# A change to a kernel

A Trainium2 kernel in raw Bass. Each change is traced through the code before it is run; then its result is given, and at the end why.

## The inputs

From the reference program:

~~~python
D_MODEL = 1024
BATCH = 1
SEQ = 256
DEPTH = 2
N_A_LAYERS = DEPTH // 2
N_B_LAYERS = DEPTH - N_A_LAYERS
MLSTM_HEADS = 4
MLSTM_INNER = 2 * D_MODEL
MLSTM_HEAD_DIM = MLSTM_INNER // MLSTM_HEADS
CONV_WIDTH = 4
MLSTM_CHUNK = 128
ATTN_HEADS = 16
ATTN_HEAD_DIM = D_MODEL // ATTN_HEADS
MOBA_BLOCK = 256
MOBA_TOPK = 3
MOBA_QCHUNK = 32
N_EXPERTS = 16
N_GROUPS = 4
EXPERTS_PER_GROUP = N_EXPERTS // N_GROUPS
MOE_TOPK = 2
D_FF_EXPERT = 512
MOE_ROW_BLOCK = 256
DEEPNORM_ALPHA = (2.0 * DEPTH) ** 0.25
DEEPNORM_BETA = (8.0 * DEPTH) ** -0.25
LN_EPS = 1e-5
N_MOD_PER_LAYER = 6
D_FF = 2816
FFN_RESID = 0.5
EPS = 1e-6
GM_WIDTH = 512
GM_GROUPS = 4
GM_GROUP_DIM = GM_WIDTH // GM_GROUPS
GM_CHUNK = 128
MLA_HEADS = 8
MLA_Q_RANK = 384
MLA_KV_RANK = 256
MLA_NOPE = 64
MLA_ROPE = 32
MLA_QK_DIM = MLA_NOPE + MLA_ROPE
MLA_V = 64
MLA_WIDTH = MLA_HEADS * MLA_V
ROPE_THETA = 10000.0
Q_BLOCK = 128
SSD_HEADS = 8
SSD_HEAD_DIM = 64
SSD_INNER = SSD_HEADS * SSD_HEAD_DIM
SSD_GROUPS = 2
def setup_inputs(seed=0):
    out = dict(first_inputs(seed))
    for name, value in second_inputs(seed + 1).items():
        if name != "x":
            out[name + "_2"] = value
    return out
def setup_inputs(seed=0):
    import zlib
    import numpy as np
    out = dict(_drawn_inputs(seed))
    spreads = {}
    factors = {'a_gn_g': 8.0,
     'a_skip': 8.0,
     'gm_v_norm_2': 7.39,
     'mla_q_norm_2': 8.0,
     'mla_kv_norm_2': 5.56,
     'mla_q_gain_2': 8.0,
     'mla_k_gain_2': 8.0,
     'ssd_conv_b_2': 3.019}
    for name, (base, spread) in spreads.items():
        noise = np.random.default_rng([zlib.crc32(name.encode()), seed]).standard_normal(out[name].shape)
        drawn = base * np.exp(spread * noise) if base else spread * noise
        out[name] = __import__('jax').numpy.asarray(drawn.astype(out[name].dtype))
    for name, factor in factors.items():
        out[name] = (out[name] * factor).astype(out[name].dtype)
    return out
~~~

## The kernel

This version passes the check below. Parts that the changes do not touch are left out, as marked.

~~~python
from contextlib import ExitStack
import numpy as np
import concourse.bass as bass
from concourse import mybir
F32 = mybir.dt.float32
F32R = mybir.dt.float32r
I32 = mybir.dt.int32
ALU = mybir.AluOpType
ACT = mybir.ActivationFunctionType
AX = mybir.AxisListType
P = 128
T = 256
TT = T // P
D = 1024
DC = D // P
DEPTH = 2
# ... lines 17 to 33 left out
FF = 2816
# ... lines 35 to 55 left out
WSLOTS = 4
# ... lines 57 to 64 left out
HB = 128
SLOTS = 64
PAIRS = NE // 2
# ... lines 68 to 71 left out
BODY = 4
STEPS = FF // HB
WBUFS = 3
# ... lines 75 to 85 left out
class Signal:
    def __init__(self, sem):
        self.sem, self.seen = sem, {}
    def upto(self, who, n=1):
        self.seen[who] = self.seen.get(who, 0) + n
        return self.seen[who]
def build(nc, A, out):
    ctx = ExitStack()
    with ctx:
        def sb(name, shape, dt=F32):
            return ctx.enter_context(nc.sbuf_tensor(name, shape, dt))
# ... lines 97 to 102 stand in the diff
            pass
        x_hi = sb("x_hi", [P, DC, T])
        with nc.sbuf_tensor("ada_parts", [P, DC * T], F32) as ada_parts:
            pass
        x_lo = sb("x_lo", [P, DC, T])
        with nc.sbuf_tensor("SQ", [P, DC, T], F32) as SQ:
# ... lines 109 to 111 left out
        ident = sb("ident", [P, P])
# ... lines 113 to 138 left out
        eps_rms = sb("eps_rms", [P, 1])
        one_c = sb("one_c", [P, 1])
        nrm = sb("nrm", [P, 2, T])
        sm = sb("sm", [P, 540])
        with nc.sbuf_tensor("arena", [P, 18904], F32) as arena:
            pass
        with ExitStack() as overlay:
            def part(name, shape):
                return overlay.enter_context(nc.sbuf_tensor(name, shape, F32))
# ... lines 148 to 151 left out
        with ExitStack() as overlay:
            wt_mix = [part(name, [P, 2, DC * P]) for name in ("wx_hi", "wx_lo")]
        with ExitStack() as overlay:
            part("before_w_in", [P, 12336])
# ... lines 156 to 163 stand in the diff
        sg = sb("sg", [P, 2, T])
        bank = [ctx.enter_context(nc.psum_tensor(f"bank{i}", [P, 512], F32)) for i in range(4)]
        yacc = [ctx.enter_context(nc.psum_tensor(f"yacc{i}", [P, 512], F32)) for i in range(4)]
        def ysum(m):
            return yacc[m // 2][:, (m % 2) * T:(m % 2 + 1) * T]
        def view(off, *shape, parts=P):
            n = int(np.prod(shape))
            v = arena[0:parts, off:off + n]
            if len(shape) == 2:
                return v.rearrange("p (a b) -> p a b", a=shape[0])
            if len(shape) == 3:
                return v.rearrange("p (a b c) -> p a b c", a=shape[0], b=shape[1])
            return v
        col = {}
        for t, rows in enumerate(TABLE):
# ... lines 179 to 182 left out
        def vec(name, i):
            t, r = col[name]
            return pcol[:, t, r + i:r + i + 1]
# ... lines 186 to 192 left out
        bank_full = [sem(f"bank_full{i}") for i in range(4)]
        bank_drained = [sem(f"bank_drained{i}") for i in range(4)]
# ... lines 195 to 198 left out
        out_landed = sem("out_landed")
# ... lines 200 to 206 left out
        x_ready = Signal(sem("x_ready"))
        sum_ready = Signal(sem("sum_ready"))
        centered = Signal(sem("centered"))
        squared = Signal(sem("squared"))
# ... lines 211 to 223 left out
        hsq_ready = Signal(sem("hsq_ready"))
        router_exp = Signal(sem("router_exp"))
# ... lines 226 to 234 stand in the diff
        y0_summed = sem("y0_summed")
        y1_summed = sem("y1_summed")
        sum_done = sem("sum_done")
        part_scattered = sem("part_scattered")
        normed = Signal(sem("normed"))
        wt_hi_ready, wt_lo_ready = sem("wt_hi_ready"), sem("wt_lo_ready")
        x_hi_ready, x_lo_ready = Signal(sem("x_hi_ready")), Signal(sem("x_lo_ready"))
# ... lines 242 to 250 left out
        down_done = Signal(sem("down_done"))
# ... lines 252 to 275 left out
        uses = {}
        freed = []
        tags = []
        def bank_of(name):
            return bank[uses[name] % 4]
        def full(name):
            k = uses[name]
            return bank_full[k % 4], k // 4 + 1
        def drained(name):
            k = uses[name]
            return bank_drained[k % 4], k // 4 + 1
# ... lines 287 to 295 left out
        def pair_drained(l, i, odd, step):
            b, n = pair_use(l, i, odd, step)
            return bank_drained[b], n + 1
        def pair_bank(l, i, odd, step):
            return bank[pair_use(l, i, odd, step)[0]]
        def pair_drain_sem(l, i, odd, step):
            return bank_drained[pair_use(l, i, odd, step)[0]]
# ... lines 303 to 309 left out
                pair(PAIRS // 2 - 1, odd)
# ... lines 311 to 321 stand in the diff
            tiles = [(f"m{l}.{tag}{m}", f"m{l}.{unit}", DC, cols, m % 4)
                     for tag, unit, cols, ms in (("cq", "cq", QR, range(3)), ("ckv", "ckv", KVR + ROPE, range(2)),
                                                 ("xbc", "xbc0", 512, range(4)), ("xbc", "xbc1", 512 + SH, range(4, 8)),
                                                 ("u", "u", GMW, range(4)), ("z", "z", SI, range(4))) for m in ms]
            split[f"mix{l}"] = first, tiles
            first += len(tiles)
            tiles = []
# ... lines 329 to 335 stand in the diff
        xin = view(512, TT, D)
# ... lines 337 to 393 left out
        Ph = [view(O2 + 3072 + 512 * i, TT, T) for i in range(2)]
# ... lines 395 to 401 stand in the diff
            mm = nc.tensor.matmul
            def fill(name):
                k = len(uses)
                uses[name] = k
                if k >= 4:
                    pe.wait_ge(bank_drained[k % 4], k // 4)
                return bank[k % 4]
            def filled(name, ins):
                ins.then_inc(bank_full[uses[name] % 4], 1)
# ... lines 411 to 427 left out
            def part_product(phase, q, hi, lo, fresh=False):
                first, tiles = split[phase]
                name, _, n, _, _ = tiles[q]
                b = fill(name)
                for i, (w, x) in enumerate(((0, hi), (1, hi), (0, lo))):
                    if i < 2:
                        pe.wait_ge((wt_hi_ready, wt_lo_ready)[i], first + q + 1)
                    w = part_tile(w, phase, q)
                    for k in range(n):
                        if fresh and i != 1:
                            ready = x_lo_ready if i else x_hi_ready
                            pe.wait_ge(ready.sem, ready.upto("pe"))
# ... lines 440 to 445 stand in the diff
                b = fill(name)
                for k in range(n):
                    if fresh is not None:
                        pe.wait_ge(fresh.sem, fresh.upto("pe"))
                    if moved is not None:
                        pe.wait_ge(*drained(f"{moved}{k}"))
                    last = mm(b[:, 0:T], ones[:, :], src[:, k, :], start=(k == 0), stop=(k == n - 1))
                filled(name, last)
# ... lines 454 to 601 left out
                head_out(h)
# ... lines 603 to 642 stand in the diff
                    down(0, j, first=(j == 0))
                with pe.Fori(1, turns) as i:
                    for j in range(BODY):
                        up(i, j + 1)
                        down(i, j)
                for j in range(rest):
# ... lines 649 to 656 stand in the diff
            def routing(l):
                b = fill(f"logits{l}")
# ... lines 659 to 883 left out
            layer_norm("ln10")
# ... lines 885 to 894 stand in the diff
                def token_major(name, i, w, src, n):
                    b = fill(name)
                    for k in range(w.shape[1]):
# ... lines 898 to 1015 left out
                for n in range(NB):
                    for hf in range(2):
                        weights(f"{t}g{n}.{hf}", wait=False)
# ... lines 1019 to 1025 left out
                    for m in range(DC):
                        part_product(f"merge{l}", q, y_hi, y_lo)
                        q += 1
                for hf in range(2):
# ... lines 1030 to 1046 stand in the diff
        def _(act):
            f = nc.scalar.activation
            def evac(name, dst, src=None, func=ACT.Copy, last=True, **kw):
                act.wait_ge(*full(name))
                ins = f(dst, bank_of(name)[0:dst.shape[0], 0:T] if src is None else src, func, **kw)
                if last:
                    ins.then_inc(drain_sem(name), 1)
            for t, rows in enumerate(TABLE):
# ... lines 1055 to 1059 left out
                if t == 0:
# ... lines 1061 to 1063 left out
                    f(cT[:, :, :], pcol[:, t_c, r_c:r_c + DC].unsqueeze(2).broadcast_to([P, DC, 32]), ACT.Silu).then_inc(c_ready, 1)
# ... lines 1065 to 1069 left out
            def conv_silu(m, dst, bias, n):
                act.wait_ge(conv_summed.sem, conv_summed.upto("act"))
                f(dst[:, m, :], dst[:, m, :], ACT.Silu, bias=vec(bias, n)).then_inc(conv_ready.sem, 1)
            def high(phase, q):
                first, tiles = split[phase]
                if q >= len(tiles):
                    return
                u = tags.index(tiles[q][1])
# ... lines 1078 to 1084 stand in the diff
                f(x_hi[:, k, :].bitcast(F32R), H[:, k, :], ACT.Copy).then_inc(x_hi_ready.sem, 1)
            for q in range(WBUFS):
                high("w_in", q)
# ... lines 1088 to 1136 left out
            def squares(fresh, moved=None):
                for k in range(DC):
                    if moved is None:
                        act.wait_ge(fresh.sem, fresh.upto("act"))
                    else:
                        act.wait_ge(*drained(f"{moved}{k}"))
                    f(SQ[:, k, :], X[:, k, :], ACT.Square).then_inc(squared.sem, 1)
            def layer_norm(tag, outs):
                squares(centered)
                evac(f"{tag}.var", nrm[:, 0, :], func=ACT.Sqrt, scale=1.0 / D, bias=eps_ln[:, :])
                for n, (dst, ready) in enumerate(outs):
                    for k in range(DC):
# ... lines 1149 to 1157 stand in the diff
                for n in range(2 * TT):
                    i, half = divmod(n, 2)
                    evac(f"ht{l}.{n}", Htok[:, i, :, half * (P // 2):(half + 1) * (P // 2)],
                         bank_of(f"ht{l}.{n}")[:, :].rearrange("p (c k) -> p k c", k=DC))
            def moe(l):
# ... lines 1163 to 1177 left out
                with act.If(flag > 0):
                    act.wait_ge(over_filled[l], 1)
                    f(gT, bank[0][0:NE, 0:T], ACT.Copy).then_inc(over_moved[l], 1)
# ... lines 1181 to 1183 left out
                            .then_inc(over_moved[l], 1)
                    with act.Fori(0, NE) as e:
# ... lines 1186 to 1192 stand in the diff
                    act.wait_ge(w_landed[u % WSLOTS], i * 48 + 48 * (u // WSLOTS + 1))
# ... lines 1194 to 1217 stand in the diff
                    step(0, j)
                with act.Fori(1, turns) as i:
# ... lines 1220 to 1260 left out
            attention("moba", AH, oa, projected)
            layer_norm("ln10", [(H, h_ready)])
# ... lines 1263 to 1276 stand in the diff
                    high(f"mix{l}", m + 2)
# ... lines 1278 to 1358 left out
                for n in range(NB):
                    for m in range(DC):
# ... lines 1361 to 1363 left out
                        if m == 0:
# ... lines 1365 to 1371 left out
                            if n:
                                act.wait_ge(*full(f"{t}br{n - 1}.{DC - 1}"))
                            f(y_hi[:, :, :].bitcast(F32R), (yA, yB, yC)[n], ACT.Copy).then_inc(y_hi_ready.sem, 1)
                    for m in range(DC):
                        high(f"merge{l}", q + WBUFS)
                        q += 1
                        if n == NB - 1:
                            act.wait_ge(merged_ready.sem, merged_ready.upto("act"))
                            f(x_hi[:, m, :].bitcast(F32R), merged[:, m, :], ACT.Copy).then_inc(x_hi_ready.sem, 1)
# ... lines 1381 to 1391 stand in the diff
            tt, ts, stt = v.tensor_tensor, v.tensor_scalar, v.scalar_tensor_tensor
            steps = [0]
            def link(ins):
                ins.then_inc(dve_steps, 1)
                steps[0] += 1
                dve.wait_ge(dve_steps, steps[0])
            def moved(name, ins):
                ins.then_inc(drain_sem(name), 1)
            def rows(ap, n):
                return ap.unsqueeze(1).broadcast_to([ap.shape[0], n, ap.shape[1]])
# ... lines 1402 to 1412 left out
            def finish_ada(n0, n1):
# ... lines 1414 to 1418 left out
                for g in range(0, 4 * ADA_UNITS, 3 * DC):
                    first, end = max(g + DC, c0), min(g + 3 * DC, c1)
# ... lines 1421 to 1441 left out
            def low(phase, q):
                first, tiles = split[phase]
                if q < len(tiles):
                    dve.wait_ge(wt_hi_ready, first + q + 1)
                    tt(part_tile(1, phase, q).bitcast(F32R), raw_tile(phase, q), part_tile(0, phase, q),
                       ALU.subtract).then_inc(wt_lo_ready, 1)
# ... lines 1448 to 1558 left out
            def layer_norm(tag, layer, s, outs=()):
# ... lines 1560 to 1602 left out
                for m in range(DC):
                    last = ts(X[:, m, :], X[:, m, :], lnv[:, 5, m:m + 1], None, ALU.add)
# ... lines 1605 to 1617 stand in the diff
                gate, e, selp = s3(0, TT, NE), s3(32, TT, NE), s3(200, TT, NE)
                top, tot = sm[:, 192:194], sm[:, 194:196]
                dve.wait_ge(*full(f"logits{l}"))
# ... lines 1621 to 1667 left out
            def moe(l):
# ... lines 1669 to 1678 left out
                def pair(i, odd):
                    last_pair = isinstance(i, int) and 2 * i + odd == PAIRS - 1
                    if not last_pair:
                        first = isinstance(i, int) and 2 * i + odd == 0
# ... lines 1683 to 1691 left out
                    v.tensor_copy(S_e, pair_bank(l, i, odd, "S")[:, 0:T]).then_inc(pair_drain_sem(l, i, odd, "S"), 1)
# ... lines 1693 to 1695 left out
                    v.tensor_copy(ye[:, 0:512], pair_bank(l, i, odd, "d0")[:, :]) \
                        .then_inc(pair_drain_sem(l, i, odd, "d0"), 1)
# ... lines 1698 to 1700 left out
                with dve.If(flag > 0):
                    blocks = FE // HB
                    dve.wait_ge(over_moved[l], NE // 2 + 1)
                    with dve.Fori(0, NE) as e:
                        for n in range(blocks):
                            dve.wait_ge(over_silu[l], e * blocks + n + 1)
                            tt(sgw_o, sg_o, gbc[:, bass.ds(e, 1), :].rearrange("p a t -> p (a t)"), ALU.mult) \
                                .then_inc(over_scaled[l], 1)
# ... lines 1709 to 1715 stand in the diff
                    tt(w_lo[:, j % 2, part, :].bitcast(F32R),
# ... lines 1717 to 1730 stand in the diff
                        for part in range(2):
# ... lines 1732 to 1744 stand in the diff
                    step(0, j)
# ... lines 1746 to 1750 left out
            def attention(tag, heads, score):
# ... lines 1752 to 1754 left out
                def scores(h):
                    name, c, S = f"{tag}.s{h}", 64 + 8 * (h % 2), Ss[h % 2]
                    dve.wait_ge(*full(name))
# ... lines 1758 to 1804 left out
            layer_norm("ln10", 1, 0, [(H, *modulation(1, 1), h_ready)])
# ... lines 1806 to 1826 stand in the diff
                dve.wait_ge(pad_cleared.sem, pad_cleared.upto("dve"))
                x8, a8, u8 = sm[:, 128:144], sm[:, 144:160], sm[:, 160:176]
                dtv, da = sm[:, 416:432].rearrange("p (i h) -> p i h", i=TT), sm[:, 432:448].rearrange("p (i h) -> p i h", i=TT)
                for name, src, n, gain, r in (("cq", cq, 3, "qn", 0), ("ckv", ckv, 2, "kvn", 1)):
                    dve.wait_ge(*drained(f"{t}{name}ms"))
# ... lines 1832 to 1935 left out
                for n in range(NB):
# ... lines 1937 to 1943 left out
                    for m in range(DC):
                        name, gate = f"{t}br{n}.{m}", sig[n % 2][:, m, :]
                        dve.wait_ge(*full(name))
# ... lines 1947 to 1956 left out
                        low(f"merge{l}", q + WBUFS)
# ... lines 1958 to 1970 stand in the diff
            def slot_free(u):
                if u >= WSLOTS:
                    sp.wait_ge(*freed[u - WSLOTS])
            def load(tag, *pieces):
# ... lines 1975 to 1979 left out
                for n, (src, k) in enumerate(pieces):
                    cols = src.shape[1]
# ... lines 1982 to 1987 left out
            def swiglu(tag, sources):
                u0, d0 = nxt[0], freed[nxt[0]][1] - 1
                assert tags[u0] == f"{tag}.0"
                def step(i, j):
                    u = (u0 + j) % WSLOTS
                    wg, wu, wd = sources(i, j)
                    o = DC * HB
                    for n, src in enumerate((wg, wu)):
                        sp.dma_start(wring[:, u, n * o:(n + 1) * o].rearrange("p (k n) -> p k n", k=DC), src) \
                            .then_inc(w_landed[u], 16)
                    sp.dma_start(wring[:, u, 2 * o:2 * o + D], wd).then_inc(w_landed[u], 16)
                turns, rest = swiglu_turns(STEPS)
                for j in range(BODY):
                    slot_free(u0 + j)
                    step(0, j)
                with sp.Fori(1, turns) as i:
                    for j in range(BODY):
                        sp.wait_ge(w_lo_ready[2], i * BODY + (d0 + j + 1 - BODY))
                        step(i, j)
                for j in range(rest):
                    sp.wait_ge(w_lo_ready[2], turns * BODY + d0 + j + 1 - BODY)
                    step(turns, j)
                nxt[0] += STEPS
# ... lines 2011 to 2087 left out
            for n in range(2):
                cols = slice(n * 512, (n + 1) * 512)
# ... lines 2090 to 2093 left out
            for l in range(DEPTH):
# ... lines 2095 to 2107 left out
                    load(f"{t}br{n}", (A["w_branch_2"][l, n], 4))
                for hf in range(2):
# ... lines 2110 to 2120 stand in the diff
            n_steps = [0]
            def link(ins):
                ins.then_inc(pool_steps, 1)
                n_steps[0] += 1
                pool.wait_ge(pool_steps, n_steps[0])
# ... lines 2126 to 2148 left out
            g.affine_select(out=alibi[:, :, :], in_=alibi[:, :, :], compare_op=ALU.is_ge, fill=NEG, **r_less_c)
            g.iota(slot_no[:, :], pattern=[[1, SLOTS]], base=1, channel_multiplier=0,
                   allow_small_or_imprecise_dtypes=True).then_inc(consts_made, 1)
            for l in range(DEPTH):
                first, tiles = split[f"mix{l}"]
                for q in range(len(tiles)):
                    pool.wait_ge(wt_hi_ready, first + q + 1)
                    g.tensor_tensor(part_tile(1, f"mix{l}", q).bitcast(F32R), raw_tile(f"mix{l}", q),
                                    part_tile(0, f"mix{l}", q), ALU.subtract).then_inc(wt_lo_ready, 1)
_INS = ['x', 'c', 'w_ada', 'b_ada', 'ln_g', 'ln_b', 'a_w_in', 'a_conv_w', 'a_conv_b', 'a_wq', 'a_wk', 'a_wv', 'a_w_if',
# ... lines 2159 to 2178 left out
~~~

## The check

Each version is built for the chip and then run in the instruction-level simulator with its race detector on. The run must end, and the outputs must be finite and agree with the reference within bounds. A version can fail by a data race, a semaphore race, a deadlock, NaN or inf, wrong values, a read of memory that it has not written, or a refusal by the build. The simulator fills memory that was never written with NaN and refuses most reads of bytes that still belong to an earlier tile. The race detector takes semaphore waits and drains, with what follows from them, as order. Queue order serves between TensorE's matmuls and transposes, except in the row-tile case below; on another engine it does not order a compute instruction's write after an earlier compute instruction's read, whatever the distance. It also counts as data races, when nothing orders them, two engines on one PSUM bank and 32-partition quadrant, reads included; two matmuls from different row tiles of one tiling mode into one bank and quadrant; and two Pool instructions in which different Q7 cores both read or both write the same 16 partitions, the cores being counted from each operand's start partition. A wait on an engine's compute instruction covers its earlier compute instructions. Most reads of SBUF or PSUM bytes last written under another tensor's name are refused, padding included.

## Change 1, to the kernel above

~~~diff
--- before.py
+++ after.py
@@ -97,6 +97,8 @@
         def sem(name):
             return ctx.enter_context(nc.semaphore(name))
         wring = sb("wring", [P, WSLOTS, WCOLS])
+        with nc.sbuf_tensor("Xt", [P, TT, D], F32) as Xt:
+            pass
         X = sb("X", [P, DC, T])
         H = sb("H", [P, DC, T])
         with nc.sbuf_tensor("H2", [P, DC, T], F32) as H2:
@@ -156,8 +158,7 @@
             wt_w_in = [part(name, [P, WBUFS, DC * P]) for name in ("wi_hi", "wi_lo")]
         w_hi = sb("w_hi", [P, 2, 3, DC * HB])
         w_lo = sb("w_lo", [P, 2, 3, DC * HB])
-        h_hi = sb("h_hi", [P, DC, T])
-        h_lo = sb("h_lo", [P, DC, T])
+        h_split = sb("h_split", [P, DC, 2, T])
         hid_hi = sb("hid_hi", [P, 2, T])
         hid_lo = sb("hid_lo", [P, 2, T])
         hid = sb("hid", [P, T])
@@ -226,9 +227,17 @@
         route_ready = Signal(sem("route_ready"))
         silu_ready = Signal(sem("silu_ready"))
         h_mix_ready = Signal(sem("h_mix_ready"))
-        h_ffn_ready = Signal(sem("h_ffn_ready"))
         h_hi_ready = Signal(sem("h_hi_ready"))
-        h_lo_ready = Signal(sem("h_lo_ready"))
+        xt_ready = sem("xt_ready")
+        squares_summed = Signal(sem("squares_summed"))
+        std_ready = Signal(sem("std_ready"))
+        rstd_ready = Signal(sem("rstd_ready"))
+        rows_scaled = Signal(sem("rows_scaled"))
+        rbc_ready = Signal(sem("rbc_ready"))
+        right_ready = sem("right_ready")
+        gate_ready = sem("gate_ready")
+        hid_split = sem("hid_split")
+        o_summed = sem("o_summed")
         w_hi_ready, w_lo_ready = ([sem(f"{name}_{part}_ready") for name in ("gate", "up", "down")]
                                   for part in ("hi", "lo"))
         hid_ready = sem("hid_ready")
@@ -311,11 +320,20 @@
         split = {}
         def raw_tile(phase, q):
             _, tag, k, cols, m = split[phase][1][q]
+            if k == 2:
+                o = m * 2 * cols
+                return wring[:, tags.index(tag) % WSLOTS, o:o + 2 * cols].rearrange("p (k n) -> p k n", k=2)
             return wring[:, tags.index(tag) % WSLOTS, 0:k * cols].rearrange("p (k n) -> p k n", k=k)[:, :, m * P:(m + 1) * P]
         def part_tile(lo, phase, q):
-            k = split[phase][1][q][2]
+            k, cols = split[phase][1][q][2:4]
+            n = cols if k == 2 else P
             w = (wt_w_in if phase == "w_in" else wt_mix if "mix" in phase else wt_merge)[lo]
-            return w[:, q % w.shape[1], 0:k * P].rearrange("p (k n) -> p k n", k=k)
+            return w[:, q % w.shape[1], 0:k * n].rearrange("p (k n) -> p k n", k=k)
+        def tile_done(phase, q):
+            name, _, k, _, m = split[phase][1][q]
+            if k == 2:
+                return o_summed, DC * int(phase[-1]) + q - (len(split[phase][1]) - DC) + 1
+            return full(name)
         split["w_in"] = 0, [(f"w_in{m}", f"a_w_in{m // 4}", DC, 512, m % 4) for m in range(2 * DIC)]
         first = 2 * DIC
         for l in range(DEPTH):
@@ -329,7 +347,7 @@
             for n in range(NB):
                 tiles += [(f"m{l}.g{n}.{m}", f"m{l}.g{n}.{m // 4}", DC, 512, m % 4) for m in range(DC)]
                 tiles += [(f"m{l}.br{n}.{m}", f"m{l}.br{n}", 4, D, m) for m in range(DC)]
-            tiles += [(f"m{l}.o{m}", f"m{l}.o{m // 4}", DC, 512, m % 4) for m in range(DC)]
+            tiles += [(f"m{l}.o{m}", f"m{l}.o{m // 4}", 2, 512, m % 4) for m in range(DC)]
             split[f"merge{l}"] = first, tiles
             first += len(tiles)
         prow = view(0, 4, P)
@@ -395,7 +413,16 @@
         CB = [view(O2 + 4096 + 512 * i, TT, T) for i in range(SG)]
         sig = [view(14400 + 2048 * i, DC, T) for i in range(2)]
         merged = view(3072, DC, T)
-        xo = view(0, TT, D)
+        right = H2[:, 0:2, :]
+        scaled = H2[:, 2:4, :]
+        squared_x = [SQ[:, 4 * i:4 * i + 4, :].rearrange("p a t -> p (a t)") for i in range(TT)]
+        x_ss, x_std, x_rstd = sm[:, 532:534], sm[:, 534:536], sm[:, 536:538]
+        row_scale = nrm[:, 0, :]
+        def x_piece(phase, n):
+            if phase == 0:
+                return full_drained[f"xt{n}"]
+            return xt_ready, 4 * (phase - 1) + n + 1
+        full_drained = {}
         block = ctx.enter_context(nc.Block())
         @block.tensor
         def _(pe):
@@ -440,6 +467,22 @@
                         last = mm(b[:, 0:T], w[:, k, :].bitcast(F32R), x[:, k, :].bitcast(F32R),
                                   start=(i + k == 0), stop=(i == 2 and k == n - 1))
                 filled(name, last)
+            def out_product(l, q, hf, m):
+                phase = f"merge{l}"
+                pe.wait_ge(wt_hi_ready, split[phase][0] + q + 1)
+                pe.wait_ge(wt_lo_ready, split[phase][0] + q + 1)
+                w_hi, w_lo = (part_tile(lo, phase, q) for lo in range(2))
+                for a in range(2):
+                    k = 2 * m + a
+                    if hf == 0:
+                        pe.wait_ge(x_hi_ready.sem, x_hi_ready.upto("pe"))
+                        pe.wait_ge(x_lo_ready.sem, x_lo_ready.upto("pe"))
+                    for i in range(TT):
+                        for n, (x, w) in enumerate(((x_hi, w_hi), (x_hi, w_lo), (x_lo, w_hi))):
+                            last = mm(yacc[2 * hf + i][:, :], x[:, k, i * P:(i + 1) * P].bitcast(F32R),
+                                      w[:, a, :].bitcast(F32R), start=(k == n == 0), stop=(k == DC - 1 and n == 2),
+                                      skip_group_check=True)
+                last.then_inc(o_summed, 1)
             def split_by(phase, q):
                 freed[-1] = wt_lo_ready, split[phase][0] + q + 1
             def column_sums(name, src, n, fresh=None, moved=None):
@@ -603,40 +646,80 @@
             def layer_norm(tag):
                 column_sums(f"{tag}.mean", X, DC, sum_ready)
                 column_sums(f"{tag}.var", SQ, DC, squared)
-            def rms_norm(tag):
-                column_sums(f"{tag}.ms", SQ, DC, squared)
+            def turn_tokens():
+                pe.wait_ge(x_ready.sem, x_ready.upto("pe", DC))
+                for n in range(4):
+                    hf, i = divmod(n, 2)
+                    b = fill(f"xt{n}")
+                    for m in range(4):
+                        last = nc.tensor.transpose(b[:, m * P:(m + 1) * P], X[:, 4 * hf + m, i * P:(i + 1) * P], ident[:, :])
+                    filled(f"xt{n}", last)
+                    full_drained[f"xt{n}"] = drained(f"xt{n}")
+            def turn_features(tag, phase):
+                for kk in range(DC // 2):
+                    if kk % 2 == 0:
+                        for i in range(TT):
+                            pe.wait_ge(*x_piece(phase, kk + i))
+                    b = fill(f"{tag}.x{kk}")
+                    for a in range(2):
+                        for i in range(TT):
+                            o = a * T + i * P
+                            k = 2 * kk + a
+                            last = nc.tensor.transpose(b[:, o:o + P], Xt[:, i, k * P:(k + 1) * P], ident[:, :])
+                    filled(f"{tag}.x{kk}", last)
+            def scale_rows():
+                pe.wait_ge(rstd_ready.sem, rstd_ready.upto("pe"))
+                for i in range(TT):
+                    last = mm(yacc[0][:, i * P:(i + 1) * P], x_rstd[:, i:i + 1].broadcast_to([P, P]), ident[:, :],
+                              start=True, stop=True)
+                last.then_inc(rows_scaled.sem, 1)
             def swiglu(tag):
                 u0, k0, d0 = len(tags), len(uses), down_done.upto("base", 0)
                 def r(ap):
                     return ap.bitcast(F32R)
                 def up(i, j, fresh=False):
-                    k = k0 + j
-                    pe.wait_ge(bank_drained[k % 4], i * (BODY // 4) + k // 4)
-                    b = bank[k % 4]
                     for g in range(2):
-                        for n, (w, x) in enumerate(((w_hi, h_hi), (w_lo, h_hi), (w_hi, h_lo))):
-                            if n < 2:
-                                pe.wait_ge((w_hi_ready, w_lo_ready)[n][g], i * BODY + (d0 + j + 1))
+                        k = k0 + 2 * j + g
+                        pe.wait_ge(bank_drained[k % 4], i * (2 * BODY // 4) + k // 4)
+                        b = bank[k % 4]
+                        pe.wait_ge(w_hi_ready[g], i * BODY + (d0 + j + 1))
+                        pe.wait_ge(w_lo_ready[g], i * BODY + (d0 + j + 1))
+                        def whole(c, start, stop):
+                            return mm(b[:, :], r(w_hi[:, j % 2, g, c * HB:(c + 1) * HB]),
+                                      r(h_split[:, c, :, :].rearrange("p a t -> p (a t)")), start=start, stop=stop,
+                                      skip_group_check=True)
+                        def left(c, start, stop):
+                            return mm(b[:, 0:T], r(w_lo[:, j % 2, g, c * HB:(c + 1) * HB]), r(h_split[:, c, 0, :]),
+                                      start=start, stop=stop, skip_group_check=True)
+                        if fresh:
                             for c in range(DC):
-                                if fresh and g == 0 and n != 1:
-                                    part = h_lo_ready if n else h_hi_ready
-                                    pe.wait_ge(part.sem, part.upto("pe"))
-                                last = mm(b[:, g * T:(g + 1) * T], r(w[:, j % 2, g, c * HB:(c + 1) * HB]), r(x[:, c, :]),
-                                          start=(n + c == 0), stop=(n == 2 and c == DC - 1))
-                    last.then_inc(bank_full[k % 4], 1)
+                                if g == 0:
+                                    pe.wait_ge(h_hi_ready.sem, h_hi_ready.upto("pe"))
+                                left(c, c == 0, False)
+                            for c in range(DC):
+                                if g == 0 and c % 2 == 0:
+                                    pe.wait_ge(*drained(f"{tag}.x{c // 2}"))
+                                last = whole(c, False, c == DC - 1)
+                        else:
+                            for c in range(DC):
+                                whole(c, c == 0, False)
+                                last = left(c, False, c == DC - 1)
+                        last.then_inc(bank_full[k % 4], 1)
                 def down(i, j, first=False, final=False):
                     for ready in (w_hi_ready, w_lo_ready):
                         pe.wait_ge(ready[2], i * BODY + (d0 + j + 1))
                     pe.wait_ge(hid_ready, i * BODY + (d0 + j + 1))
-                    for m in range(DC):
-                        if final and m and m % 2 == 0:
+                    for y in range(4):
+                        hf, t = divmod(y, 2)
+                        if final and y:
                             last.then_inc(sum_done, 1)
                         for n, (w, x) in enumerate(((w_hi, hid_hi), (w_lo, hid_hi), (w_hi, hid_lo))):
-                            last = mm(ysum(m), r(w[:, j % 2, 2, m * P:(m + 1) * P]), r(x[:, j % 2, :]),
-                                      start=first and m % 2 == 0 and n == 0, stop=final and m % 2 == 1 and n == 2,
-                                      skip_group_check=True)
+                            last = mm(yacc[y][:, :], r(x[:, j % 2, t * P:(t + 1) * P]),
+                                      r(w[:, j % 2, 2, hf * 512:(hf + 1) * 512]), start=first and n == 0,
+                                      stop=final and n == 2, skip_group_check=True)
                     last.then_inc(down_done.sem, 1)
                 up(0, 0, True)
+                scale_rows()
                 turns, rest = divmod(STEPS - 1, BODY)
                 for j in range(BODY):
                     up(0, j + 1)
@@ -649,8 +732,9 @@
                     up(turns, j + 1)
                     down(turns, j)
                 down(turns, rest, final=True)
+                for s in range(2 * STEPS):
+                    uses[f"{tag}.{s}"] = k0 + s
                 for s in range(STEPS):
-                    uses[f"{tag}.{s}"] = k0 + s
                     tags.append(f"{tag}.{s}")
                     freed.append((w_lo_ready[2], d0 + s + 1))
                 down_done.upto("base", STEPS)
@@ -885,10 +969,12 @@
             routing(1)
             moe(1)
             layer_norm("ln11")
+            turn_tokens()
             for l in range(DEPTH):
-                rms_norm(f"f1{l}")
+                turn_features(f"f1{l}", 3 * l)
                 swiglu(f"f1{l}")
-                rms_norm(f"mx{l}")
+                turn_features(f"mx{l}", 3 * l + 1)
+                scale_rows()
                 t = f"m{l}."
                 def unit(tag, k, n):
                     return weights(t + tag)[:, 0:k * n].rearrange("p (k n) -> p k n", k=k)
@@ -1030,17 +1116,10 @@
                     weights(f"{t}o{hf}", wait=False)
                     split_by(f"merge{l}", q + 3)
                     for m in range(4):
-                        part_product(f"merge{l}", q, x_hi, x_lo, hf + m == 0)
+                        out_product(l, q, hf, m)
                         q += 1
-                rms_norm(f"f2{l}")
+                turn_features(f"f2{l}", 3 * l + 2)
                 swiglu(f"f2{l}")
-            pe.wait_ge(x_ready.sem, DC * (1 + 2 * DEPTH))
-            for i in range(TT):
-                for hf in range(2):
-                    b = fill(f"out{i}.{hf}")
-                    for m in range(4):
-                        last = nc.tensor.transpose(b[:, m * P:(m + 1) * P], X[:, 4 * hf + m, i * P:(i + 1) * P], ident[:, :])
-                    filled(f"out{i}.{hf}", last)
         def swiglu_turns(steps):
             return divmod(steps, BODY)
         @block.scalar
@@ -1078,7 +1157,7 @@
                 act.wait_ge(w_landed[u % WSLOTS], 48 * (u // WSLOTS + 1))
                 bufs = 2 if "mix" in phase else WBUFS
                 if q >= bufs:
-                    act.wait_ge(*full(tiles[q - bufs][0]))
+                    act.wait_ge(*tile_done(phase, q - bufs))
                 f(part_tile(0, phase, q).bitcast(F32R), raw_tile(phase, q), ACT.Copy).then_inc(wt_hi_ready, 1)
             for k in range(DC):
                 act.wait_ge(h_ready.sem, h_ready.upto("act"))
@@ -1149,9 +1228,17 @@
                         act.wait_ge(normed.sem, normed.upto("act"))
                         offset = lnv[:, 2 * n + 1, k:k + 1] if dst is not X else vec("ln_b", (2 * DEPTH - 1) * DC + k)
                         f(dst[:, k, :], dst[:, k, :], ACT.Identity, bias=offset).then_inc(ready.sem, 1)
-            def rms_norm(tag, moved=None):
-                squares(x_ready, moved)
-                evac(f"{tag}.ms", nrm[:, 0, :], func=ACT.Sqrt, scale=1.0 / D, bias=eps_rms[:, :])
+            def token_scale(phase):
+                for i in range(TT):
+                    for hf in range(2):
+                        act.wait_ge(*x_piece(phase, 2 * hf + i))
+                    last = f(squared_x[i], Xt[:, i, :], ACT.Square, accum_out=x_ss[:, i:i + 1])
+                last.then_inc(squares_summed.sem, 1)
+                act.wait_ge(squares_summed.sem, squares_summed.upto("act"))
+                f(x_std, x_ss, ACT.Sqrt, scale=1.0 / D, bias=eps_rms[:, :]).then_inc(std_ready.sem, 1)
+            def scale_rows():
+                act.wait_ge(rows_scaled.sem, rows_scaled.upto("act"))
+                f(row_scale, yacc[0][:, 0:T], ACT.Copy).then_inc(rbc_ready.sem, 1)
             def routing(l):
                 act.wait_ge(*drained(f"logits{l}"))
                 f(sm[:, 32:64], sm[:, 32:64], ACT.Exp).then_inc(router_exp.sem, 1)
@@ -1186,7 +1273,7 @@
                         for n in range(FE // HB):
                             act.wait_ge(over_up[l], e * (FE // HB) + n + 1)
                             f(sg_o, bank[1][:, 0:T], ACT.Silu).then_inc(over_silu[l], 1)
-            def swiglu(tag, n):
+            def swiglu(tag, n, gain, l, phase):
                 k0, d0, u0 = uses[f"{tag}.0"], n * STEPS, tags.index(f"{tag}.0")
                 def high(i, j, part):
                     u = u0 + j
@@ -1194,24 +1281,33 @@
                     f(w_hi[:, j % 2, part, :].bitcast(F32R), wring[:, u % WSLOTS, part * DC * HB:(part + 1) * DC * HB],
                       ACT.Copy).then_inc(w_hi_ready[part], 1)
                 def step(i, j, ahead=2):
-                    k = k0 + j
-                    act.wait_ge(bank_full[k % 4], i + k // 4 + 1)
-                    f(sg[:, j % 2, :], bank[k % 4][:, 0:T], ACT.Silu).then_inc(silu_ready.sem, 1)
-                    if ahead == 2:
-                        for part in range(2):
-                            high(i, j + 2, part)
+                    first = isinstance(i, int) and i == j == 0
+                    for g in range(2):
+                        k = k0 + 2 * j + g
+                        act.wait_ge(bank_full[k % 4], i * (2 * BODY // 4) + k // 4 + 1)
+                        if not first:
+                            act.wait_ge(bank_drained[(k - 2) % 4], i * (2 * BODY // 4) + (k - 2) // 4 + 1)
+                        f(right[:, g, :], bank[k % 4][:, T:2 * T], ACT.Copy).then_inc(right_ready, 1)
+                        if first and g == 0:
+                            scale_rows()
+                        if ahead == 2:
+                            high(i, j + 2, g)
+                    act.wait_ge(gate_ready, i * BODY + (d0 + j + 1))
+                    f(sg[:, j % 2, :], scaled[:, 0, :], ACT.Silu).then_inc(silu_ready.sem, 1)
                     if ahead >= 1:
-                        if not (isinstance(i, int) and i == j == 0):
+                        if not first:
                             act.wait_ge(down_done.sem, i * BODY + (d0 + j))
                         high(i, j + 1, 2)
-                high(0, 0, 0)
-                for k in range(DC):
-                    act.wait_ge(h_ffn_ready.sem, h_ffn_ready.upto("act"))
-                    f(h_hi[:, k, :].bitcast(F32R), H[:, k, :], ACT.Copy).then_inc(h_hi_ready.sem, 1)
-                    if k == 3:
-                        high(0, 0, 1)
-                high(0, 1, 0)
-                high(0, 1, 1)
+                for j in range(2):
+                    for part in range(2):
+                        high(0, j, part)
+                for kk in range(DC // 2):
+                    act.wait_ge(*full(f"{tag}.x{kk}"))
+                    for a in range(2):
+                        k = 2 * kk + a
+                        f(h_split[:, k, 0, :].bitcast(F32R), bank_of(f"{tag}.x{kk}")[:, a * T:(a + 1) * T], ACT.Copy,
+                          scale=vec(gain, l * DC + k)).then_inc(h_hi_ready.sem, 1)
+                token_scale(phase)
                 high(0, 0, 2)
                 turns, rest = swiglu_turns(STEPS)
                 for j in range(BODY):
@@ -1263,14 +1359,21 @@
             routing(1)
             moe(1)
             layer_norm("ln11", [(X, x_ready)])
+            act.wait_ge(*full("xt3"))
+            for n in range(4):
+                hf, i = divmod(n, 2)
+                evac(f"xt{n}", Xt[:, i, hf * 512:(hf + 1) * 512], bank_of(f"xt{n}")[:, :])
             for l in range(DEPTH):
-                rms_norm(f"f1{l}")
-                swiglu(f"f1{l}", 2 * l)
-                rms_norm(f"mx{l}")
+                swiglu(f"f1{l}", 2 * l, "ffn1", l, 3 * l)
                 t = f"m{l}."
                 high(f"mix{l}", 0)
+                token_scale(3 * l + 1)
+                scale_rows()
                 for k in range(DC):
-                    act.wait_ge(h_mix_ready.sem, h_mix_ready.upto("act"))
+                    if k % 2 == 0:
+                        act.wait_ge(h_mix_ready.sem, h_mix_ready.upto("act"))
+                    else:
+                        act.wait_ge(*drained(f"mx{l}.x{k // 2}"))
                     f(x_hi[:, k, :].bitcast(F32R), H[:, k, :], ACT.Copy).then_inc(x_hi_ready.sem, 1)
                 high(f"mix{l}", 1)
                 for m in range(3):
@@ -1381,11 +1484,7 @@
                 for m in range(DC):
                     high(f"merge{l}", q + WBUFS)
                     q += 1
-                rms_norm(f"f2{l}", f"{t}o")
-                swiglu(f"f2{l}", 2 * l + 1)
-            for i in range(TT):
-                for hf in range(2):
-                    evac(f"out{i}.{hf}", xo[:, i, hf * 512:(hf + 1) * 512], bank_of(f"out{i}.{hf}")[:, :])
+                swiglu(f"f2{l}", 2 * l + 1, "ffn2", l, 3 * l + 2)
         @block.vector
         def _(dve):
             v = nc.vector
@@ -1605,13 +1704,9 @@
                 link(last)
             def modulation(layer, s):
                 return (layer * 2 + s) * 3 * DC, ((layer * 2 + s) * 3 + 1) * DC
-            def rms_norm(tag, gain, l, ready):
-                dve.wait_ge(*drained(f"{tag}.ms"))
-                link(v.reciprocal(nrm[:, 0, :], nrm[:, 0, :]))
-                for k in range(DC):
-                    stt(H[:, k, :], X[:, k, :], vec(gain, l * DC + k), nrm[:, 0, :], ALU.mult, ALU.mult) \
-                        .then_inc(ready.sem, 1)
-                dve.wait_ge(ready.sem, ready.upto("dve", DC))
+            def token_rstd():
+                dve.wait_ge(std_ready.sem, std_ready.upto("dve"))
+                v.reciprocal(x_rstd, x_std).then_inc(rstd_ready.sem, 1)
             def routing(l):
                 def s3(a, n, m):
                     return sm[:, a:a + n * m].rearrange("p (n m) -> p n m", n=n)
@@ -1709,7 +1804,7 @@
                             dve.wait_ge(over_scaled[l], e * blocks + n + 1)
                             tt(hid_o, sgw_o, bank[1][:, T:2 * T], ALU.mult).then_inc(over_hid[l], 1)
                     dve.wait_ge(over_down[l], NE * blocks)
-            def swiglu(tag, n):
+            def swiglu(tag, n, gain, l, ahead):
                 k0, d0, u0 = uses[f"{tag}.0"], n * STEPS, tags.index(f"{tag}.0")
                 def low(i, j, part):
                     dve.wait_ge(w_hi_ready[part], i * BODY + (d0 + j + 1))
@@ -1717,14 +1812,24 @@
                        wring[:, (u0 + j) % WSLOTS, part * DC * HB:(part + 1) * DC * HB], w_hi[:, j % 2, part, :],
                        ALU.subtract).then_inc(w_lo_ready[part], 1)
                 def step(i, j, ahead=2):
-                    k = k0 + j
+                    first = isinstance(i, int) and i == j == 0
+                    for g in range(2):
+                        k = k0 + 2 * j + g
+                        dve.wait_ge(right_ready, i * (2 * BODY) + (2 * (d0 + j) + g + 1))
+                        tt(scaled[:, g, :], bank[k % 4][:, 0:T], right[:, g, :], ALU.add).then_inc(bank_drained[k % 4], 1)
+                    for g in range(2):
+                        k = k0 + 2 * j + g
+                        dve.wait_ge(bank_drained[k % 4], i * (2 * BODY // 4) + k // 4 + 1)
+                    if first:
+                        dve.wait_ge(rbc_ready.sem, rbc_ready.upto("dve"))
+                    tt(scaled, scaled, rows(row_scale, 2), ALU.mult).then_inc(gate_ready, 1)
+                    dve.wait_ge(gate_ready, i * BODY + (d0 + j + 1))
                     dve.wait_ge(silu_ready.sem, i * BODY + (d0 + j + 1))
-                    if not (isinstance(i, int) and i == j == 0):
+                    if not first:
                         dve.wait_ge(hid_ready, i * BODY + (d0 + j))
-                    up = bank[k % 4][:, T:2 * T]
-                    tt(hid[:, :], sg[:, j % 2, :], up, ALU.mult)
-                    tt(hid_hi[:, j % 2, :].bitcast(F32R), sg[:, j % 2, :], up, ALU.mult).then_inc(bank_drained[k % 4], 1)
-                    dve.wait_ge(bank_drained[k % 4], i + k // 4 + 1)
+                    tt(hid[:, :], sg[:, j % 2, :], scaled[:, 1, :], ALU.mult)
+                    tt(hid_hi[:, j % 2, :].bitcast(F32R), sg[:, j % 2, :], scaled[:, 1, :], ALU.mult).then_inc(hid_split, 1)
+                    dve.wait_ge(hid_split, i * BODY + (d0 + j + 1))
                     tt(hid_lo[:, j % 2, :].bitcast(F32R), hid[:, :], hid_hi[:, j % 2, :], ALU.subtract) \
                         .then_inc(hid_ready, 1)
                     if ahead == 2:
@@ -1732,13 +1837,19 @@
                             low(i, j + 2, part)
                     if ahead >= 1:
                         low(i, j + 1, 2)
-                low(0, 0, 0)
-                for k in range(DC):
-                    dve.wait_ge(h_hi_ready.sem, h_hi_ready.upto("dve"))
-                    tt(h_lo[:, k, :].bitcast(F32R), H[:, k, :], h_hi[:, k, :], ALU.subtract).then_inc(h_lo_ready.sem, 1)
-                low(0, 0, 1)
-                low(0, 1, 0)
-                low(0, 1, 1)
+                if ahead:
+                    for j in range(2):
+                        for part in range(2):
+                            low(0, j, part)
+                    return
+                for kk in range(DC // 2):
+                    dve.wait_ge(h_hi_ready.sem, h_hi_ready.upto("dve", 2))
+                    for a in range(2):
+                        k = 2 * kk + a
+                        last = stt(h_split[:, k, 1, :].bitcast(F32R), bank_of(f"{tag}.x{kk}")[:, a * T:(a + 1) * T],
+                                   vec(gain, l * DC + k), h_split[:, k, 0, :], ALU.mult, ALU.subtract)
+                    moved(f"{tag}.x{kk}", last)
+                token_rstd()
                 low(0, 0, 2)
                 turns, rest = swiglu_turns(STEPS)
                 for j in range(BODY):
@@ -1806,21 +1917,41 @@
             routing(1)
             moe(1)
             layer_norm("ln11", 1, 1)
-            done = [0]
-            def half_step(tag):
-                swiglu(tag, done[0] // STEPS)
-                done[0] += STEPS
-                for m in range(DC):
-                    if m < DC - 2:
-                        dve.wait_ge(sum_done, (done[0] // STEPS - 1) * (DC // 2 - 1) + m // 2 + 1)
+            halves = [(f"f{i + 1}{l}", 2 * l + i, f"ffn{i + 1}", l) for l in range(DEPTH) for i in range(2)]
+            def ffn_weights(n):
+                swiglu(*halves[n], True)
+            def half_step(n):
+                swiglu(*halves[n], False)
+                if n % 2 and n + 1 < len(halves):
+                    ffn_weights(n + 1)
+                for y in range(4):
+                    hf, i = divmod(y, 2)
+                    if y < 3:
+                        dve.wait_ge(sum_done, 3 * n + y + 1)
                     else:
-                        dve.wait_ge(down_done.sem, done[0])
-                    stt(X[:, m, :], ysum(m), 0.5, X[:, m, :], ALU.mult, ALU.add).then_inc(x_ready.sem, 1)
+                        dve.wait_ge(down_done.sem, (n + 1) * STEPS)
+                    x = Xt[:, i, hf * 512:(hf + 1) * 512]
+                    stt(x, yacc[y][:, :], 0.5, x, ALU.mult, ALU.add).then_inc(xt_ready, 1)
+            ffn_weights(0)
             for l in range(DEPTH):
-                rms_norm(f"f1{l}", "ffn1", l, h_ffn_ready)
-                half_step(f"f1{l}")
-                rms_norm(f"mx{l}", "mix", l, h_mix_ready)
+                half_step(2 * l)
+                token_rstd()
+                dve.wait_ge(rbc_ready.sem, rbc_ready.upto("dve"))
                 for k in range(DC):
+                    kk, a = divmod(k, 2)
+                    name = f"mx{l}.x{kk}"
+                    dve.wait_ge(*full(name))
+                    last = stt(H[:, k, :], bank_of(name)[:, a * T:(a + 1) * T], vec("mix", l * DC + k), row_scale,
+                               ALU.mult, ALU.mult)
+                    if a:
+                        moved(name, last)
+                    else:
+                        last.then_inc(h_mix_ready.sem, 1)
+                for k in range(DC):
+                    if k % 2 == 0:
+                        dve.wait_ge(h_mix_ready.sem, h_mix_ready.upto("dve"))
+                    else:
+                        dve.wait_ge(*drained(f"mx{l}.x{k // 2}"))
                     x_low(H, k)
                 t = f"m{l}."
                 v.memset(xb[:, :, 0:PAD], 0.0).then_inc(pad_cleared.sem, 1)
@@ -1958,13 +2089,18 @@
                         q += 1
                         if n == NB - 1:
                             x_low(merged, m)
-                for m in range(DC):
-                    dve.wait_ge(*full(f"{t}o{m}"))
-                    moved(f"{t}o{m}", tt(X[:, m, :], bank_of(f"{t}o{m}")[:, 0:T], X[:, m, :], ALU.add))
+                def add_out(hf):
+                    for i in range(TT):
+                        dve.wait_ge(o_summed, DC * l + 4 * (hf + 1))
+                        x = Xt[:, i, hf * 512:(hf + 1) * 512]
+                        tt(x, yacc[2 * hf + i][:, :], x, ALU.add).then_inc(xt_ready, 1)
+                for m in range(DC - WBUFS):
                     low(f"merge{l}", q + WBUFS)
                     q += 1
-                rms_norm(f"f2{l}", "ffn2", l, h_ffn_ready)
-                half_step(f"f2{l}")
+                add_out(0)
+                ffn_weights(2 * l + 1)
+                add_out(1)
+                half_step(2 * l + 1)
         @block.sync
         def _(sp):
             nxt = [0]
@@ -2110,11 +2246,12 @@
                     load(f"{t}o{hf}", (A["w_out_2"][l][:, hf * 512:(hf + 1) * 512], DC))
                 swiglu(f"f2{l}", ffn(A["ffn2_w_in_2"][l], A["ffn2_w_out_2"][l]))
             assert nxt[0] == len(tags)
-            for i in range(TT):
-                for hf in range(2):
-                    sp.wait_ge(*drained(f"out{i}.{hf}"))
-            sp.dma_start(out[0].rearrange("(i p) d -> p i d", p=P), xo).then_inc(out_landed, 16)
-            sp.wait_ge(out_landed, 16)
+            for n in range(4):
+                hf, i = divmod(n, 2)
+                sp.wait_ge(*x_piece(3 * DEPTH, n))
+                sp.dma_start(out[0][i * P:(i + 1) * P, hf * 512:(hf + 1) * 512], Xt[:, i, hf * 512:(hf + 1) * 512]) \
+                    .then_inc(out_landed, 16)
+            sp.wait_ge(out_landed, 4 * 16)
         @block.gpsimd
         def _(pool):
             g = nc.gpsimd
~~~

### Trace

1. Hunks in order:
 - Allocation: `Xt` [P,2,1024] lies under `X`. `h_split` [P,8,2,256] replaces `h_hi`/`h_lo`.
 - Semaphores: `xt_ready`, `right_ready`, `gate_ready`, `hid_split`, `o_summed` and others are added. `h_ffn_ready` and `h_lo_ready` go.
 - Tiles: `raw_tile`, `part_tile` and `tile_done` gain a k == 2 case for the `o` tiles.
 - Names: `right` and `scaled` are views of `H2` (under `x_hi`), `squared_x` of `SQ` (under `sq_lo`), and `row_scale` of `nrm`. `x_ss`, `x_std` and `x_rstd` are `sm` 532..538.
 - PE: `out_product`, `turn_tokens`, `turn_features` and `scale_rows`; two banks per `up`; `down` into `yacc[y]`, token-major.
 - ACT: `token_scale` and `scale_rows`; early `high` calls in `swiglu`; `high(f"mix{l}", 0)` before `token_scale`.
 - DVE: `token_rstd`, `ffn_weights`, `half_step(n)` and `add_out`.
 - SP: four output DMAs from `Xt`.

2. Is `Xt` written while `X` is still read? ACT does `act.wait_ge(*full("xt3"))` before its four `evac`s, and PE's transposes finish in order. All 16 reads of `X` are over. The four fills use four banks, so none needs an `xt` drain. Later code reads `Xt` only.

3. `xt_ready` counts. Each `half_step` gives 4 and each `add_out` pair gives 4. Phase 1 waits for 1..4, phase 2 for 5..8, phase 6 for 21..24; 6 × 4 = 24 increments exist. Piece n = 2·hf + i agrees with `y` in `half_step`. `turn_features` takes pieces 0, 1 at kk = 0 and 2, 3 at kk = 2, which hold features k = 0..3 and 4..7.

4. Bits in `up`. Fresh: `left(0)` starts, clearing the bank, and fills columns 0..255; `whole(0)` then adds there and overwrites 256..511, whose bits are clear. The Trainium skill's PSUM page states this add-or-overwrite rule per bit. Non-fresh: `whole(0)` starts. Left plus right gives hi·hi + lo·hi + hi·lo, the former sum.

5. Bank conflicts on `x{kk}`? DVE waits `h_hi_ready.upto("dve", 2)`, so both ACT reads precede its own. `up` waits for the bank's drain, and `whole(c)` for `drained(x{c//2})`. For the next use, `i * (2 * BODY // 4) + k // 4` gives two uses per bank per turn, matching eight fills over four banks. In `step`, ACT's copy of columns 256..511 increments `right_ready` before DVE reads columns 0..255 of that bank.

6. `yacc[0]` serves `scale_rows` and `down`. `down(0,0)` waits `hid_ready`, which follows `rbc_ready`, hence ACT's read of `yacc[0]`. PE's `scale_rows` write waits `rstd_ready`, which DVE issues after the earlier sums. Ordered on both sides.

7. `out_product`: `start=(k == n == 0)` is true once per bank. Tile m holds chunks 2m and 2m+1 at `m * 2 * cols` = 1024·m, and 2·512 = 1024 words fit the buffer row. `o_summed` reaches 8 per layer, and `add_out(0)` waits 8l + 4. DVE needs five more `low`s, for tiles 3..7, and the loop is `DC - WBUFS` = 5.

8. Removed waits. `rms_norm("mx")` on ACT ran `squares(x_ready)`, eight waits on DVE's additions, which followed the last `down`. Then came `high(f"mix{l}", 0)`. Now ACT runs `swiglu(...)`, then `high(f"mix{l}", 0)`, and only then `token_scale`, which waits for `xt_ready`. What may that `high` and its dependants overwrite?

9. Layout. `arena`, the overlays and `w_hi` all begin at the same offset. In words from there: `wx_hi` 0..2047, `wx_lo` 2048..4095. `w_hi` [P,2,3,1024] puts buffer 0 gate at 0, up at 1024, down at 2048..3071; buffer 1 starts at 3072. So `wx_hi` slot 0 lies on buffer 0's gate, and `wx_lo` slot 0 lies exactly on buffer 0's down weights.

10. Last steps: STEPS = 2816/128 = 22; `divmod(21, 4)` = (5, 1). PE ends `up(21)`, `down(20)`, `down(21)`. Step 20 has local j = 0, hence buffer 0: `down(20)` reads `w_hi[:, 0, 2, ...]`, words 2048..3071.

11. What does ACT know at `high("mix", 0)`? Step 21 waits for `bank_full` of both halves of `up(21)`, for `bank_drained` and for `gate_ready`. On PE, `up(21)` comes before `down(20)`. The `down_done` wait sits under `if ahead >= 1`; in step 20 it asks for d0 + 20, meaning downs 0..19. The call lines for the last steps are left out, but step 21 has no step 22 whose down weights could be prepared, so it must run with ahead 0. DVE's `gate_ready` in step 21 depends on `right_ready` and banks, not on `down(20)`.

12. ACT's own write to words 0..1023 is safe, since gate weights of buffer 0 were last read by `up(20)`. It then increments `wt_hi_ready`. Pool waits only `pool.wait_ge(wt_hi_ready, first + q + 1)` and writes `part_tile(1, "mix0", 0)`: words 2048..3071. Could the weight load add an order? The `cq` unit u takes the slot of u−4 = `f10.18`, freed by `w_lo_ready[2]` at d0 + 19, a DVE split made before `down(18)`. That gives nothing after `down(19)`. Could Pool be ordered through earlier loop entries? Tile 0 is its first in the layer; no PE wait stands there.

13. So Pool's write of `wx_lo` slot 0 and PE's read in `down(20)` touch the same bytes with no order. In time `down(20)` may well finish first, as step 21 on ACT and DVE is long, but no wait says so.

14. The same pattern at f2: ACT's early `high`s and DVE's `ffn_weights` run with o5..o7 possibly outstanding (last wait o4). Whether they hit `wt_merge` depends on left-out lines. For f1 of layer 1, gate and up parts alone are rewritten, after `bank_full` of `up(21)`: ordered.

15. Forecast: counts and arithmetic hold, but moving the mix split ahead of the wait on the sums leaves Pool's write against PE's `down(20)` read unordered on every schedule. The race detector should report this in layer 0.

Verdict before the run: it fails with a data race (chance of passing: 10 in 100).

### Result

The version failed with a data race.

~~~text
RaceCondition: Single-core race (core 0)
WRITE(wx_lo) without proper synchronization with prior op READ(w_hi) which is PE instruction #4262, but this WRITE is only synchronized with PE instructions through #4256.
Prior Instruction I-4955 :  PE Matmult out=[dt.float32@yacc1_set:[[512, 128], [1, 512]]] in=[dt.float32r@w_hi_set+2048:[[6144, 128], [1, 512]], dt.float32r@hid_lo_set+128:[[512, 128], [1, 128]]] start_tensor_calc=False stop_tensor_calc=False tile_size=(128, 128) tile_position=(0, 0) 
Current Instruction I-18953 :  PL TensorTensor wait:S[wt_hi_ready]>=33 out=[dt.float32r@wx_lo_set:[[2048, 128], [1, 1024]]] in=[dt.float32@wring_set+8320:[[16640, 128], [384, 8], [1, 128]], dt.float32@wx_hi_set:[[2048, 128], [1, 1024]]] op=AluOpType.subtract  update:S[wt_lo_ready]++1
~~~

## Trying a fix

Step 13 found it: Pool's `wx_lo` write at `wt_hi_ready` 33 meets `down(20)`'s `w_hi+2048` read, PE #4262. ACT must wait for that down before `high`. Step 14's likely twin, `wt_merge`, needs all eight `o_summed` before `f2`.

~~~diff
--- before.py
+++ after.py
@@ -1367,4 +1367,5 @@
                 swiglu(f"f1{l}", 2 * l, "ffn1", l, 3 * l)
                 t = f"m{l}."
+                act.wait_ge(down_done.sem, (2 * l + 1) * STEPS - 1)
                 high(f"mix{l}", 0)
                 token_scale(3 * l + 1)
@@ -1485,4 +1486,5 @@
                     high(f"merge{l}", q + WBUFS)
                     q += 1
+                act.wait_ge(o_summed, DC * (l + 1))
                 swiglu(f"f2{l}", 2 * l + 1, "ffn2", l, 3 * l + 2)
         @block.vector
~~~

Counts 21 and 65 of `down_done` cover `down(20)` in each layer, and Pool inherits that through `wt_hi_ready`. `down(21)` reads words 5120..6143, outside the mix buffers. The `o_summed` wait also orders DVE's `ffn_weights` through `w_hi_ready`. Neither awaited count needs later ACT work, so no deadlock should arise. The remaining risk is a second fault hidden behind this first one, in the rewritten banks or views. Chance of passing: 69 in 100.

The patched version passed the check.

The run confirms the pair of waits; it was not run on a chip. The `down_done` wait cures the reported race, and also holds ACT's own split, which step 12 found safe. The `o_summed` wait was not tested alone and is not proven needed: where `wt_merge` lies rests on left-out lines, so "needs all eight" in the try is only a guess. It gives up the overlap of `f2`'s first splits, ACT's and DVE's, with `o5` to `o7`.

## Why change 1 failed

Bytes that overlays share need an order between the last reader under one name and the first writer under the other. The Trainium skill's architecture page calls unsynchronised access to the same memory a real hazard.

Before the change, `rms_norm(f"mx{l}")` gave that order ahead of `high(f"mix{l}", 0)`: its `squares(x_ready)` waited for DVE's sums. A chip could read overwritten weights if Pool came first (not run).

The trace in hindsight. The forecast was right. Steps 9 to 13 decided it, with the same pair of accesses, in layer 0, as the message prints.

Step 8 is false in "DVE's additions, which followed the last `down`". Only m = 6 and 7 waited on `down_done`; m = 0..5 waited on `sum_done`, raised inside the final `down`. The order held all the same: `sum_done` is raised in `down(21)`, which PE runs after `down(20)`, so even the first wait put `down(20)` before the split.

Step 11 rested on left-out call lines for ahead 0. The message bears it out, since synchronisation ends at #4256. Step 14's doubt about `wt_merge` also rested on left-out lines. Neither run settles it: the failing run reported the layer 0 pair, and the patched version already waits for all eight `o_summed` before `f2`.

To carry over. When a preparation step moves ahead of a wait on finished sums, check which overlaid bytes it and the engines it signals write, and whether the last reader under the other name is covered by a remaining wait.
